# A change to a kernel

A Trainium2 kernel in Tile. Each change is traced through the code before it is run; then its result is given, and at the end why.

## The reference

~~~python
import jax, jax.numpy as jnp
from jax import lax
import numpy as np
D_MODEL = 1024
BATCH = 1
SEQ = 512
DEPTH = 1
N_META = 16
FOX_HEAD_DIM = 128
FOX_WIDTH = D_MODEL
FOX_HEADS = FOX_WIDTH // FOX_HEAD_DIM
FOX_BLOCK = 128
MLSTM_WIDTH = 2 * D_MODEL
MLSTM_HEADS = 4
MLSTM_V_DIM = MLSTM_WIDTH // MLSTM_HEADS
MLSTM_QK_DIM = MLSTM_V_DIM // 2
MLSTM_CHUNK = 128
CONV_WIDTH = 4
EPS = 1e-6
SPLIT_SIZES = (
    FOX_WIDTH, FOX_WIDTH, FOX_WIDTH,
    FOX_HEADS,
    FOX_WIDTH,
    2 * MLSTM_HEADS * MLSTM_QK_DIM,
    MLSTM_WIDTH,
    MLSTM_HEADS, MLSTM_HEADS,
    MLSTM_WIDTH,
    MLSTM_WIDTH,
    D_MODEL, D_MODEL,
)
N_IN = sum(SPLIT_SIZES)
SPLIT_POINTS = tuple(int(p) for p in np.cumsum(SPLIT_SIZES)[:-1])
kernel_name = 'hybrid_fox_mlstm_block'
def rms_norm(x, gain):
    xf = x.astype(jnp.float32)
    y = xf * lax.rsqrt(jnp.mean(xf * xf, axis=-1, keepdims=True) + EPS)
    return (y * gain.astype(jnp.float32)).astype(x.dtype)
def causal_conv(x, w, b):
    y = lax.conv_general_dilated(x, w[:, None, :], window_strides=(1,),
                                 padding=[(CONV_WIDTH - 1, 0)],
                                 dimension_numbers=('NWC', 'WIO', 'NWC'),
                                 feature_group_count=x.shape[-1])
    return y + b
def forgetting_attention(q, k, v, log_f):
    L = q.shape[1]
    cum = jnp.cumsum(log_f, axis=1).transpose(0, 2, 1)
    scale = FOX_HEAD_DIM ** -0.5
    edges = [0] + list(range(N_META, L + 1, FOX_BLOCK))
    outs = []
    for s0, s1 in zip(edges[:-1], edges[1:]):
        scores = jnp.einsum('bqhd,bkhd->bhqk', q[:, s0:s1], k[:, :s1]).astype(jnp.float32) * scale
        decay = cum[:, :, s0:s1, None] - cum[:, :, None, :s1]
        causal = jnp.arange(s0, s1)[:, None] >= jnp.arange(s1)[None, :]
        p = jax.nn.softmax(jnp.where(causal, scores + decay, -jnp.inf), axis=-1)
        outs.append(jnp.einsum('bhqk,bkhd->bqhd', p.astype(v.dtype), v[:, :s1]))
    return jnp.concatenate(outs, axis=1)
def mlstm_chunk(state, chunk):
    c_mat, n_vec, m = state
    q, k, v, log_i, log_f = chunk
    T = q.shape[2]
    b = jnp.cumsum(log_f, axis=-1)
    causal = jnp.tril(jnp.ones((T, T), dtype=bool))
    log_d = jnp.where(causal, b[..., :, None] - b[..., None, :] + log_i[..., None, :], -jnp.inf)
    log_inter = b + m[..., None]
    m_t = jnp.maximum(log_inter, jnp.max(log_d, axis=-1))
    d = jnp.exp(log_d - m_t[..., None])
    inter = jnp.exp(log_inter - m_t)
    s = jnp.einsum('bhtd,bhsd->bhts', q, k) * d
    num = inter[..., None] * jnp.einsum('bhtd,bhde->bhte', q, c_mat) + jnp.einsum('bhts,bhse->bhte', s, v)
    den = inter * jnp.einsum('bhtd,bhd->bht', q, n_vec) + jnp.sum(s, axis=-1)
    h = num / jnp.maximum(jnp.abs(den), jnp.exp(-m_t))[..., None]
    b_last = b[..., -1]
    log_w = b_last[..., None] - b + log_i
    m_new = jnp.maximum(b_last + m, jnp.max(log_w, axis=-1))
    w = jnp.exp(log_w - m_new[..., None])
    decay = jnp.exp(b_last + m - m_new)
    kw = k * w[..., None]
    c_new = decay[..., None, None] * c_mat + jnp.einsum('bhsd,bhse->bhde', kw, v)
    n_new = decay[..., None] * n_vec + jnp.sum(kw, axis=2)
    return (c_new, n_new, m_new), h
def mlstm_scan(q, k, v, log_i, log_f):
    B, L, H, _ = q.shape
    n_real = L - N_META
    nc = n_real // MLSTM_CHUNK
    f32 = jnp.float32
    q, k, v = (t.astype(f32).transpose(0, 2, 1, 3) for t in (q, k, v))
    log_i, log_f = log_i.transpose(0, 2, 1), log_f.transpose(0, 2, 1)
    state = (jnp.zeros((B, H, MLSTM_QK_DIM, MLSTM_V_DIM), f32),
             jnp.zeros((B, H, MLSTM_QK_DIM), f32),
             jnp.zeros((B, H), f32))
    state, h_meta = mlstm_chunk(state, tuple(t[:, :, :N_META] for t in (q, k, v, log_i, log_f)))
    def to_chunks(t):
        t = t[:, :, N_META:]
        t = t.reshape((B, H, nc, MLSTM_CHUNK) + t.shape[3:])
        return jnp.moveaxis(t, 2, 0)
    _, h_real = lax.scan(mlstm_chunk, state, tuple(to_chunks(t) for t in (q, k, v, log_i, log_f)))
    h_real = jnp.moveaxis(h_real, 0, 2).reshape(B, H, n_real, MLSTM_V_DIM)
    return jnp.concatenate([h_meta, h_real], axis=2).transpose(0, 2, 1, 3)
def hybrid_layer(x, g_pre, g_post, w_in, b_fox_f, conv_w, conv_b, b_i, b_f, g_head, w_a, w_b, w_o):
    B, L, _ = x.shape
    h = rms_norm(x, g_pre)
    z = h @ w_in
    (fq, fk, fv, ff, fz, mqk, mv, mi, mf, mo, mz, ga, gb) = jnp.split(z, SPLIT_POINTS, axis=-1)
    log_fa = jax.nn.log_sigmoid((ff + b_fox_f).astype(jnp.float32))
    oa = forgetting_attention(fq.reshape(B, L, FOX_HEADS, FOX_HEAD_DIM),
                              fk.reshape(B, L, FOX_HEADS, FOX_HEAD_DIM),
                              fv.reshape(B, L, FOX_HEADS, FOX_HEAD_DIM), log_fa).reshape(B, L, FOX_WIDTH)
    ya = (oa * jax.nn.silu(fz)) @ w_a
    qk = jax.nn.silu(causal_conv(mqk, conv_w, conv_b))
    mq, mk = jnp.split(qk, 2, axis=-1)
    mq = mq.reshape(B, L, MLSTM_HEADS, MLSTM_QK_DIM) * (MLSTM_QK_DIM ** -0.5)
    mk = mk.reshape(B, L, MLSTM_HEADS, MLSTM_QK_DIM)
    log_ib = (mi + b_i).astype(jnp.float32)
    log_fb = jax.nn.log_sigmoid((mf + b_f).astype(jnp.float32))
    hb = mlstm_scan(mq, mk, mv.reshape(B, L, MLSTM_HEADS, MLSTM_V_DIM), log_ib, log_fb).astype(x.dtype)
    hb = jax.nn.sigmoid(mo).reshape(B, L, MLSTM_HEADS, MLSTM_V_DIM) * hb
    hb = rms_norm(hb, g_head.reshape(MLSTM_HEADS, MLSTM_V_DIM)).reshape(B, L, MLSTM_WIDTH)
    yb = (hb * jax.nn.silu(mz)) @ w_b
    merged = jax.nn.sigmoid(ga) * ya + jax.nn.sigmoid(gb) * yb
    return x + rms_norm(merged @ w_o, g_post)
def setup_inputs(seed: int = 0) -> dict:
    key = jax.random.key(seed)
    ks = jax.random.split(key, 14)
    def normal(k, shape, scale):
        return jax.random.normal(k, shape, jnp.float32) * scale
    qk_cols = 2 * MLSTM_HEADS * MLSTM_QK_DIM
    return {
        'x': normal(ks[0], (BATCH, SEQ, D_MODEL), 1.0),
        'meta_tokens': normal(ks[1], (N_META, D_MODEL), 1.0),
        'norm_pre': 1.0 + normal(ks[2], (DEPTH, D_MODEL), 0.02),
        'norm_post': 1.0 + normal(ks[3], (DEPTH, D_MODEL), 0.02),
        'w_in': normal(ks[4], (DEPTH, D_MODEL, N_IN), D_MODEL ** -0.5),
        'b_fox_f': jnp.linspace(1.0, 5.0, FOX_HEADS, dtype=jnp.float32)[None] + normal(ks[5], (DEPTH, FOX_HEADS), 0.1),
        'conv_w': normal(ks[6], (DEPTH, CONV_WIDTH, qk_cols), CONV_WIDTH ** -0.5),
        'conv_b': normal(ks[7], (DEPTH, qk_cols), 0.02),
        'b_mlstm_i': normal(ks[8], (DEPTH, MLSTM_HEADS), 0.1),
        'b_mlstm_f': jnp.linspace(3.0, 6.0, MLSTM_HEADS, dtype=jnp.float32)[None] + normal(ks[9], (DEPTH, MLSTM_HEADS), 0.1),
        'mlstm_head_norm': 1.0 + normal(ks[10], (DEPTH, MLSTM_WIDTH), 0.02),
        'w_a': normal(ks[11], (DEPTH, FOX_WIDTH, D_MODEL), FOX_WIDTH ** -0.5),
        'w_b': normal(ks[12], (DEPTH, MLSTM_WIDTH, D_MODEL), MLSTM_WIDTH ** -0.5),
        'w_o': normal(ks[13], (DEPTH, D_MODEL, D_MODEL), D_MODEL ** -0.5),
    }
def reference(x, meta_tokens, norm_pre, norm_post, w_in, b_fox_f, conv_w, conv_b,
              b_mlstm_i, b_mlstm_f, mlstm_head_norm, w_a, w_b, w_o):
    B = x.shape[0]
    meta = jnp.broadcast_to(meta_tokens[None].astype(x.dtype), (B, N_META, x.shape[-1]))
    h = jnp.concatenate([meta, x], axis=1)
    for l in range(DEPTH):
        h = hybrid_layer(h, norm_pre[l], norm_post[l], w_in[l], b_fox_f[l], conv_w[l], conv_b[l],
                         b_mlstm_i[l], b_mlstm_f[l], mlstm_head_norm[l], w_a[l], w_b[l], w_o[l])
    return h[:, N_META:]
_drawn_inputs = setup_inputs
def setup_inputs(seed=0):
    import zlib
    import numpy as np
    out = dict(_drawn_inputs(seed))
    spreads = {}
    factors = {'norm_post': 12.998, 'conv_b': 6.803, 'b_mlstm_i': 64.0, 'mlstm_head_norm': 12.426}
    for name, (base, spread) in spreads.items():
        noise = np.random.default_rng([zlib.crc32(name.encode()), seed]).standard_normal(out[name].shape)
        drawn = base * np.exp(spread * noise) if base else spread * noise
        out[name] = __import__('jax').numpy.asarray(drawn.astype(out[name].dtype))
    for name, factor in factors.items():
        out[name] = (out[name] * factor).astype(out[name].dtype)
    return out
~~~

## The kernel

This version passes the check below. Parts that the changes do not touch are left out, as marked.

~~~python
from contextlib import ExitStack
import concourse.bass as bass
import concourse.tile as tile
from concourse import mybir
from concourse.masks import make_causal_mask, make_identity
from concourse._compat import with_exitstack
F32 = mybir.dt.float32
F32R = mybir.dt.float32r
BF16 = mybir.dt.bfloat16
AF = mybir.ActivationFunctionType
ALU = mybir.AluOpType
P = 128
DM = 1024
KC = DM // P
SEQ = 512
NM = 16
# ... lines 17 to 22 stand in the diff
MD = 256
MV = 512
EPS = 1e-6
# ... lines 26 to 28 left out
C_MO, C_MZ, C_GA, C_GB = 8208, 10256, 12304, 13328
OFF = [0, 512, 896, 1152]
OFFM = 1280
NPACK = 1792
BLK = [(c, j) for c in range(NCH) for j in range(c + 1)]
# ... lines 34 to 40 stand in the diff
OFFP = [0, 256, 640, 1152]
@with_exitstack
def tile_hybrid_block(ctx: ExitStack, tc: tile.TileContext, x, meta, norm_pre, norm_post, w_in, b_fox_f,
                      conv_w, conv_b, b_i, b_f, g_head, w_a, w_b, w_o, out):
    nc = tc.nc
    V, S, G, T = nc.vector, nc.scalar, nc.gpsimd, nc.tensor
    x2, out2 = x[0], out[0]
    win, wa, wb, wo = w_in[0], w_a[0], w_b[0], w_o[0]
    dram = ctx.enter_context(tc.tile_pool(name="dram", bufs=1, space=bass.MemoryType.DRAM))
    cp = ctx.enter_context(tc.tile_pool(name="const", bufs=1))
    wp = ctx.enter_context(tc.tile_pool(name="wts", bufs=4))
    pa = ctx.enter_context(tc.tile_pool(name="pa", bufs=8, space=bass.MemoryType.PSUM))
    def f(ap):
        return ap.bitcast(F32)
    def psum1(name):
        return pa.tile([P, 512], F32, tag="pa", name=name)
    def banks(name, n):
        return [psum1(f"{name}_{i}") for i in range(n)]
    def line(pool, name, n=1, parts=P, **kw):
# ... lines 60 to 70 stand in the diff
    wk = ctx.enter_context(tc.tile_pool(name="work", bufs=1))
    c1 = ctx.enter_context(ExitStack())
    mw = c1.enter_context(tc.tile_pool(name="mlstm", bufs=1))
    def sb(shape, dt, tag, name, pool=None, **kw):
        n = 1
        for d in shape[1:]:
            n *= d
        size = BYTES.get(tag, 4096)
        t = (pool or wk).tile([shape[0], size // (2 if dt == BF16 else 4)], dt, tag=tag, name=name, **kw)[:, 0:n]
        if len(shape) == 3:
            t = t.rearrange("p (a b) -> p a b", a=shape[1])
        elif len(shape) == 4:
            t = t.rearrange("p (a b c) -> p a b c", a=shape[1], b=shape[2])
        return t
    wsrc = sb([P, 512], BF16, "y", "wsrc", bufs=2)
# ... lines 86 to 89 left out
    def warm_up(n):
        for _ in range(n):
            T.matmul(warm, wsrc[:, 0:P], wsrc, start=True, stop=True)
    def wload(src, k0, nk, c0, nc_, name):
        raws = []
        hk = 1024 // nc_
        for u in range(nk // hk):
            raw = wp.tile([P, hk, nc_], F32, tag="raw", bufs=4, name=f"{name}_r{u}")
            r0 = k0 + u * hk * P
# ... lines 99 to 113 stand in the diff
        return (lambda k, a, b: his[k // hk][:, k % hk, a:b]), (lambda k, a, b: los[k // hk][:, k % hk, a:b])
    def mm3(ps, ah, al, bh, bl, start, stop, **kw):
        T.matmul(ps, ah, bh, start=start, stop=False, **kw)
        T.matmul(ps, ah, bl, start=False, stop=False, **kw)
        T.matmul(ps, al, bh, start=False, stop=stop, **kw)
    def proj_t(ps, w, m):
# ... lines 120 to 129 stand in the diff
    def proj_n(ps, w, b):
        o = ps[b // 2][:, (b % 2) * 256:(b % 2) * 256 + 256]
        s0 = NM + b * P
        for k in range(KC):
            mm3(o, hh[:, k, s0:s0 + P], hl[:, k, s0:s0 + P], w[0](k, 0, 256), w[1](k, 0, 256),
                k == 0, k == KC - 1)
    def proj_wide(pn, w, pm=None):
        for k0 in range(0, KC, 2):
            for b in range(NCH):
                s0 = NM + b * P
                for k in (k0, k0 + 1):
                    mm3(pn[b], hh[:, k, s0:s0 + P], hl[:, k, s0:s0 + P], w[0](k, 0, 512), w[1](k, 0, 512),
# ... lines 142 to 155 stand in the diff
        def blk(t, i, j):
            return t[:, 4 * i:4 * i + 4, NM + 256 * j:NM + 256 * j + 256]
        t = {}
        def cut(i, l):
            hi = sb([P, 4, 256], F32R, f"t{i}h", f"t{i}h", mw)
            S.activation(hi, l, AF.Copy)
            lo = sb([P, 4, 256], F32R, f"t{i}l", f"t{i}l", mw)
            V.tensor_tensor(lo, l, f(hi), ALU.subtract)
            t[i] = hi, lo
        def diff(o, a, b):
            V.tensor_tensor(o, f(blk(hh, *a)), f(blk(hh, *b)), ALU.subtract)
            V.tensor_tensor(o, o, f(blk(hl, *a)), ALU.add)
            V.tensor_tensor(o, o, f(blk(hl, *b)), ALU.subtract)
# ... lines 169 to 172 left out
        V.scalar_tensor_tensor(l2, l1, -1.0, f(blk(hh, 1, 1)), ALU.mult, ALU.subtract)
        V.tensor_tensor(l2, l2, f(blk(hl, 1, 1)), ALU.subtract)
# ... lines 175 to 177 left out
        V.tensor_tensor(l4, l2, f(blk(hh, 1, 0)), ALU.add)
        V.tensor_tensor(l4, l4, f(blk(hl, 1, 0)), ALU.add)
# ... lines 180 to 184 left out
        TB["b11"] = blk(hh, 0, 0), blk(hl, 0, 0)
        TB["b21"] = blk(hh, 1, 0), blk(hl, 1, 0)
        TB["b22"] = blk(hh, 1, 1), blk(hl, 1, 1)
# ... lines 188 to 196 stand in the diff
        (r0,), (r1,) = (wload(win, 512 * i, 4, c0, 256, f"{name}{i}")[0] for i in range(2))
        a, b = slice(0, P), slice(P, 2 * P)
        o = {"a11": split(r0[:, :, a], f"{name}a", ("whs", "wls"), mw, 2)}
        G.tensor_tensor(r0[:, :, a], r0[:, :, a], r0[:, :, b], ALU.add)
        G.tensor_tensor(r0[:, :, b], r0[:, :, b], r1[:, :, b], ALU.add)
        x, y = split(r0, f"{name}b")
        o["s3"], o["s1"] = (x[:, :, a], y[:, :, a]), (x[:, :, b], y[:, :, b])
        x, y = split(r1, f"{name}c")
        o["a12"], o["a22"] = (x[:, :, a], y[:, :, a]), (x[:, :, b], y[:, :, b])
        V.tensor_tensor(r1[:, :, b], r0[:, :, a], r1[:, :, b], ALU.add)
        V.tensor_tensor(r1[:, :, a], r1[:, :, a], r1[:, :, b], ALU.add)
        x, y = split(r1, f"{name}d")
        o["s4"], o["s2"] = (x[:, :, a], y[:, :, a]), (x[:, :, b], y[:, :, b])
        return o
    def st_wide(c0, name):
        a11, a21, a12, a22 = (wload(win, 512 * i, 4, c0 + 256 * j, 256, f"{name}{i}{j}")[0][0]
                              for i in range(2) for j in range(2))
        o = {"a11": split(a11, f"{name}a")}
        G.tensor_tensor(a11, a11, a21, ALU.add)
        G.tensor_tensor(a21, a21, a22, ALU.add)
# ... lines 217 to 225 left out
    def st_products(o, units):
        begun = set()
        def prod(d, w, t):
            (wh_, wl_), (th, tl) = o[w], TB[t]
            for m, (wz, yx, _, ts) in enumerate(units):
                bank = wz if d in "WZ" else yx
                dst = bank[:, 0:256] if d in "WY" else bank[:, 256:512]
                first = (m, d in "WZ") not in begun
                begun.add((m, d in "WZ"))
                for k in range(4):
                    st, sp = first and k == 0, k == 3
                    if ts is None:
                        mm3(dst, wh_[:, k, :], wl_[:, k, :], th[:, k, :], tl[:, k, :], st, sp, skip_group_check=True)
                    else:
                        mm3(dst, th[:, k, ts], tl[:, k, ts], wh_[:, k, :], wl_[:, k, :], st, sp, skip_group_check=True)
        def halves(bank):
            return bank.rearrange("p (s n) -> p s n", s=2)
        prod("X", "a11", "b11")
        prod("Y", "s3", "t3")
        for wz, yx, snap, _ in units:
            S.activation(snap[:, 0:2], halves(yx), AF.Copy)
        prod("Z", "s1", "t1")
        prod("W", "a12", "b21")
        for wz, yx, snap, _ in units:
            S.activation(snap[:, 3], wz[:, 256:512], AF.Copy)
        prod("Y", "a22", "t4")
        prod("X", "s2", "t2")
        for wz, yx, snap, _ in units:
            S.activation(snap[:, 2], yx[:, 256:512], AF.Copy)
        prod("Z", "s4", "b22")
        for wz, yx, snap, _ in units:
            V.tensor_tensor(yx[:, 256:512], snap[:, 0], yx[:, 256:512], ALU.subtract)
            V.tensor_tensor(halves(yx), halves(yx), snap[:, 2:4], ALU.subtract)
        for wz, yx, snap, _ in units:
            V.tensor_tensor(halves(wz), halves(wz), snap[:, 1:3], ALU.add)
# ... lines 261 to 265 left out
    for u in range(2):
        T.matmul(pgs[u], ones1, g1[:, u * 512:u * 512 + 512], start=True, stop=True)
    wg_raw = sb([P, KC, 16], F32, "t3l", "wg_raw", mw)
    def gate_load(q, i):
        rows = slice(i * 512, i * 512 + 512)
        for o, c in ((0, C_FF), (8, C_MI)):
            q.dma_start(wg_raw[:, 4 * i:4 * i + 4, o:o + 8], win[rows, c:c + 8].rearrange("(k p) n -> p k n", p=P))
    gate_load(nc.scalar, 1)
    xs = []
    for b in range(NCH):
# ... lines 276 to 278 left out
        if b == 0:
            load0 = wload(win, 0, KC, C_MV, 256, "wv00")
        elif b == 1:
            gate_load(nc.sync, 0)
    xm = sb([NM, 2, 512], F32, "qk0l", "xm")
    nc.sync.dma_start(xm, meta.rearrange("t (u d) -> t u d", u=2))
    xs.append((xm, NM))
    pin = tc.keep_in_program_order
    rstd = []
    def stat_part(b):
        xt, n = xs[b]
# ... lines 290 to 296 stand in the diff
                                       scale=1.0, scalar=0.0, accum_out=ss))
            pin(V.tensor_tensor(ss, ss, half, ALU.add))
# ... lines 299 to 305 stand in the diff
        xt, n = xs[b]
        for u in range(2):
            xu = xt[:, u, :]
            gain = pgs[u] if b < 2 else gpre[:, u, :]
            pin(V.scalar_tensor_tensor(xu, xu, rstd[b][:n], gain[:n], ALU.mult, ALU.mult))
    def turn_half(b, u):
        xt, n = xs[b]
        ps = psum1(f"tr{b}_{u}")
        pv = ps.rearrange("p (k t) -> p k t", k=4)[:, :, 0:n]
        for k in range(4):
            T.transpose(pv[:, k, :], xt[:, u, k * P:k * P + P], ident[:n, :n])
        return pv
    def hi_half(b, u, pv):
        n = xs[b][1]
        t0 = NM + b * P if b < NCH else 0
        dst = hh[:, u * 4:u * 4 + 4, t0:t0 + n]
        pin(S.activation(dst, pv, AF.Copy))
        return dst
    def lo_half(b, u, pv, dst):
        n = xs[b][1]
        t0 = NM + b * P if b < NCH else 0
        pin(V.tensor_tensor(hl[:, u * 4:u * 4 + 4, t0:t0 + n], pv, f(dst), ALU.subtract))
# ... lines 328 to 331 left out
    def v_tiles(h):
        vh = sb([P, NCH, MV + 16], F32R, "vh", f"vh{h}")[:, :, 0:MV + 2]
# ... lines 334 to 342 stand in the diff
        o = u * 256
        for i in range(2):
            pv = ps[i].rearrange("p (b n) -> p b n", b=2)
            dst = vh[:, 2 * i:2 * i + 2, o:o + 256]
            S.activation(dst, pv, AF.Copy)
            V.tensor_tensor(vl[:, 2 * i:2 * i + 2, o:o + 256], pv, f(dst), ALU.subtract)
        pm = psum1(f"pvm{h}{u}")
        proj_m(pm[:, 0:256], w)
        v_meta(vm[:, o:o + 256], pm[:, 0:256])
    def v_chunk(h, u):
        return wchunk(win, 0, KC, C_MV + h * MV + u * 256, 256, f"wv{h}{u}")
    def v_split(vh, vl, vm, pn, pm):
        for b in range(NCH):
            S.activation(vh[:, b, 0:MV], pn[b], AF.Copy)
            V.tensor_tensor(vl[:, b, 0:MV], pn[b], f(vh[:, b, 0:MV]), ALU.subtract)
        v_meta(vm[:, 0:MV], pm)
    def v_part(h):
        v = v_tiles(h)
        w = wchunk(win, 0, KC, C_MV + h * MV, MV, f"wv{h}")
        pn = banks(f"pv{h}", NCH)
        pm = psum1(f"pvm{h}")
        proj_wide(pn, w, pm)
        v_split(*v, pn, pm)
        return v
    NG = 272
    raws, hk, _, _ = load0
# ... lines 369 to 408 left out
    for b in range(NCH):
# ... lines 410 to 415 left out
        s0 = NM + b * P
        for k in range(KC):
            if k == KC // 2:
                norm_part(b + 1)
            mm3(pv0[b][:, 0:NG], hh[:, k, s0:s0 + P], hl[:, k, s0:s0 + P], w0[0](k, 0, NG), w0[1](k, 0, NG),
# ... lines 421 to 423 left out
    w_first = [wsplit(lq, pin)]
    b_fr = line(cp, "b_fr", parts=12)
    b_ir = line(cp, "b_ir", parts=12)
# ... lines 427 to 431 left out
    stg = ybf[:, 7 * L + 2 * P:7 * L + 3 * P]
    V.memset(stg, 0.0)
    nc.sync.dma_start(stg[0:64, :], conv_w[0].rearrange("j (m p) -> (j m) p", p=P))
# ... lines 435 to 444 stand in the diff
    G.memset(mask_t, 0.0)
    G.affine_select(out=mask_t, in_=mask_t, compare_op=ALU.is_ge, fill=-BIG, base=0,
                    pattern=[[1, P]], channel_multiplier=-1)
    gn = sb([P, NCH + 1, 24], F32, "t1l", "gn", mw)
    V.memset(gn[:, :, 12:20], 0.0)
    v0 = v_tiles(0)
    vh, vl, vm = v0
    for b in range(NCH):
        pg = pv0[b]
        for d, o, n in ((0, 256, 8), (8, 268, 4), (20, 264, 4)):
            V.tensor_copy(gn[:, b, d:d + n], pg[:, o:o + n])
        S.activation(vh[:, b, 0:256], pg[:, 0:256], AF.Copy)
        V.tensor_tensor(vl[:, b, 0:256], pg[:, 0:256], f(vh[:, b, 0:256]), ALU.subtract)
    pf, pi, pm2 = psum1("pgf"), psum1("pgi"), psum1("pgm")
    def gate_rows(bs):
        for b in bs:
            T.transpose(pf[0:12, b * P:b * P + P], gn[:, b, 0:12], ident)
            T.transpose(pi[0:12, b * P:b * P + P], gn[:, b, 12:24], ident)
    gate_rows(range(3))
# ... lines 464 to 470 stand in the diff
    for i in range(2):
        T.transpose(pm2[0:12, i * P:i * P + P], gn[:, NCH, i * 12:i * 12 + 12], ident)
    pst = psum1("gct")
    T.transpose(pst[:, 0:P], stg, ident)
    V.tensor_copy(gc, pst[:, 0:96])
    fx, gi, e, y1, ln, bc, mx = (ybf[0:12, i * L:i * L + L] for i in range(7))
    ones = y1
    gms = ybf[0:12, 7 * L:7 * L + 2 * P].rearrange("p (i t) -> p i t", i=2)
    V.tensor_copy(gms, pm2[0:12, 0:2 * P].rearrange("p (i t) -> p i t", i=2))
    S.activation(fx[:, NM:L], pf[0:12, :], AF.Identity, bias=b_fr)
    V.scalar_tensor_tensor(fx[:, 0:NM], gms[:, 0, 0:NM], b_fr, gms[:, 0, 64:64 + NM], ALU.add, ALU.add)
    V.tensor_scalar(gi[:, NM:L], pi[0:12, :], b_ir, None, ALU.add)
    V.scalar_tensor_tensor(gi[:, 0:NM], gms[:, 1, 0:NM], b_ir, gms[:, 1, 64:64 + NM], ALU.add, ALU.add)
    S.activation(e, fx, AF.Abs)
    S.activation(e, e, AF.Exp, scale=-1.0)
    V.tensor_scalar(y1, e, 1.0, None, ALU.add)
    S.activation(ln, y1, AF.Ln)
    V.scalar_tensor_tensor(y1, y1, -1.0, e, ALU.add, ALU.subtract)
    V.scalar_tensor_tensor(ln, fx, 0.0, ln, ALU.min, ALU.subtract)
    V.tensor_tensor(ln, ln, y1, ALU.add)
    lf = ln
    G.memset(ones, 1.0)
    edges = [0] + [NM + c * P for c in range(NCH + 1)]
    for s0, s1 in zip(edges[:-1], edges[1:]):
        V.tensor_tensor_scan(bc[:, s0:s1], ones[:, s0:s1], lf[:, s0:s1], 0.0, ALU.mult, ALU.add)
    a = gi
    V.tensor_tensor(a, gi, bc, ALU.subtract)
    ac = sb([12, NCH, L], F32, "big_h", "ac")
    for c in range(NCH):
        k0, k1 = NM + c * P, NM + (c + 1) * P
        V.tensor_scalar(ac[:, c, 0:k0], ac[:, c - 1, 0:k0] if c else a[:, 0:k0], bc[:, k0 - 1:k0], None, ALU.add)
        V.tensor_copy(ac[:, c, k0:k1], a[:, k0:k1])
    mp = line(cp, "mp", NCH, 12)
    V.tensor_tensor_scan(mx[:, 0:NM], a[:, 0:NM], a[:, 0:NM], 0.0, ALU.max, ALU.max)
    for c in range(NCH):
        k0, k1 = NM + c * P, NM + (c + 1) * P
# ... lines 507 to 524 left out
    def columns():
# ... lines 526 to 529 left out
        for c in range(NCH):
            T.transpose(pcv[:, NB + c, :], mr[:, c, :], ident[0:12, 0:12])
            T.transpose(pcv[:, NB + NCH + c, :], mt[:, c * P:(c + 1) * P], ident[0:12, 0:12])
        V.tensor_copy(col[:, 0:NB + NCH, :], pcv[:, 0:NB + NCH, :])
        S.activation(col[:, NB + NCH:, :], pcv[:, NB + NCH:, :], AF.Exp, scale=-1.0)
    def decay(h):
        nm = sb([P, SEQ], F32, "y", f"nm{h}", bufs=2)
        nc.sync.dma_start(nm, d_nm[8 + h:9 + h, :].to_broadcast([P, SEQ]))
        dm = sb([P, NCH, P], F32, "y", f"dm{h}", bufs=2)
        G.tensor_tensor(dm, nm.rearrange("p (c t) -> p c t", c=NCH),
                        mask_t.unsqueeze(1).to_broadcast([P, NCH, P]), ALU.add)
# ... lines 541 to 546 left out
        for c in range(NCH):
            S.activation(w[:, OFFM + c * P:OFFM + (c + 1) * P], nm[:, c * P:(c + 1) * P], AF.Exp,
                         bias=col[:, NB + c, 8 + h:9 + h])
        return w
    def conv_part(h, which):
        w = w_first[which] if h == 0 else wsplit(conv_load(h, which))
        z = sb([P, 2, L + 3], F32, "w", f"z{which}{h}")
        G.memset(z[:, :, 0:3], 0.0)
        n = SEQ if which == 0 else L
# ... lines 556 to 571 stand in the diff
            ys.append(y)
        for m in range(2):
            mi = which * 8 + h * 2 + m
            y = ys[m]
            for j in range(3):
                V.scalar_tensor_tensor(y[:, t0:L], z[:, m, t0 + j:L + j], gc[:, j * 16 + mi:j * 16 + mi + 1],
                                       y[:, t0:L], ALU.mult, ALU.add)
            sg = sb([P, L], F32, "vm" if h else "t4l", f"sg{which}{h}{m}", wk if h else mw)
            S.activation(sg[:, t0:L], y[:, t0:L], AF.Sigmoid)
            V.scalar_tensor_tensor(y[:, t0:L], y[:, t0:L], MD ** -0.5 if which == 0 else 1.0, sg[:, t0:L],
                                   ALU.mult, ALU.mult)
            S.activation(hi[:, m, :], y[:, t0:L], AF.Copy)
            V.tensor_tensor(lo[:, m, :], y[:, t0:L], f(hi[:, m, :]), ALU.subtract)
        return hi, lo
    def score_part(h, q, k, w):
        qh, ql = q
        kh, kl = k
        kr2 = sb([P, 2, 2, P], F32R, "y", f"kr{h}", bufs=2)
        krh, krl = kr2[:, 0], kr2[:, 1]
        for kr, ks in ((krh, kh), (krl, kl)):
            for d in range(2):
                G.tensor_copy(kr[:, d, :].rearrange("p (g t) -> p g t", g=4),
                              f(ks[:, d, 0:32]).unsqueeze(1).to_broadcast([P, 4, 32]))
        wh = sb([P, NPACK], F32R, "big_h", f"wh{h}")
        wl = sb([P, NPACK], F32R, "big_l", f"wl{h}")
        for j in range(NCH + 1):
            n = SEQ - j * P if j < NCH else SEQ
            t0 = SEQ - n
            o = OFF[j] if j < NCH else OFFM
            ps = psum1(f"ps{h}{j}")
            for d in range(2):
                if j < NCH:
                    s0 = NM + j * P
# ... lines 605 to 612 left out
            else:
                V.tensor_tensor(wh[96:128, o:o + n], w[96:128, o:o + n], f(wh[96:128, o:o + n]), ALU.subtract)
        return wh, wl
    def mo_plain(h):
        so = yb[:, 4:8, :]
        w = wchunk(win, 0, KC, C_MO + h * MV, MV, f"wo{h}")
        pn = banks(f"po{h}", NCH)
        proj_wide(pn, w)
        for b in range(NCH):
            S.activation(so[:, b, :], pn[b], AF.Sigmoid)
        return so
    def mo_part(h):
        so = sb([P, NCH, MV], F32, "w", f"so{h}")
        pn = banks(f"po{h}", NCH)
        snaps = [so.rearrange("p s (m n) -> p m s n", m=2)[:, m] for m in range(2)]
        units = [(pn[m], pn[2 + m], snaps[m], slice(m * P, m * P + P)) for m in range(2)]
        st_products(st_wide(C_MO + h * MV, f"wo{h}"), units)
        dry = line(wk, f"dry{h}", 1, tag="ss", bufs=8)
        pin(S.activation(dry, mhalf, AF.Sigmoid))
        for i in (1, 0):
            for m in range(2):
                dst = so[:, :, i * 256:i * 256 + 256].rearrange("p (s m) n -> p m s n", m=2)[:, m]
                S.activation(dst, units[m][i].rearrange("p (s n) -> p s n", s=2), AF.Sigmoid)
        return so
# ... lines 637 to 644 stand in the diff
            mi = 80 + h * 4 + u * 2 + m
            V.scalar_tensor_tensor(g[:, m, :], ps[m], gc[:, mi:mi + 1], g[:, m, :], ALU.mult, ALU.mult)
        return g
    def value_part(h, wpk, v, so, hts, chunks):
        wh, wl = wpk
        vh, vl, vm = v
        for c in chunks:
            pn = (psum1(f"pna{h}{c}"), psum1(f"pnb{h}{c}"))
            for u in (1, 0):
                o, n = u * 256, 256 + 2 * u
                for j in range(c + 1):
                    s0 = OFF[j] + (c - j) * P
# ... lines 657 to 663 stand in the diff
            V.tensor_tensor(r, pn[1][:, 256:257], r, ALU.max)
            V.reciprocal(r, r)
            if c % 2:
                ht2 = sb([P, 2, MV], F32, ("qk0h", "qk0l")[c // 2], f"ht{h}{c}")
            ht = ht2[:, c % 2, :]
            for u in range(2):
                V.scalar_tensor_tensor(ht[:, u * 256:u * 256 + 256], pn[u][:, 0:256], r,
                                       so[:, c, u * 256:u * 256 + 256], ALU.mult, ALU.mult)
            junk = sb([P, MV], BF16, "y", f"mjunk{h}{c}", bufs=2)
# ... lines 673 to 679 stand in the diff
    def turn_part(h, hts, gz):
        bh = sb([P, 4, SEQ], F32R, "big_h", f"bh{h}")
        bl = sb([P, 4, SEQ], F32R, "big_l", f"bl{h}")
        for c in range(NCH):
            pt = psum1(f"pht{h}{c}")
            pv = pt.rearrange("p (e t) -> p e t", e=4)
            for e_ in range(4):
                T.transpose(pv[:, e_, :], hts[c][:, e_ * P:(e_ + 1) * P], ident)
            y = sb([P, 4, P], F32, "y", f"yt{h}{c}", bufs=2)
            for u in range(2):
                V.tensor_tensor(y[:, 2 * u:2 * u + 2, :], pv[:, 2 * u:2 * u + 2, :], gz[u][:, :, c * P:(c + 1) * P], ALU.mult)
            S.activation(bh[:, :, c * P:(c + 1) * P], y, AF.Copy)
            V.tensor_tensor(bl[:, :, c * P:(c + 1) * P], y, f(bh[:, :, c * P:(c + 1) * P]), ALU.subtract)
        return bh, bl
    def wb_part(h, b):
        bh, bl = b
        for u in range(2):
            w = wchunk(wb, h * MV, 4, u * 512, 512, f"wb{h}{u}")
            for m2 in range(2):
# ... lines 699 to 704 left out
                for i in range(2):
                    dst = yb[:, u * 4 + m2 * 2 + i, :]
                    if h == 0:
                        V.tensor_copy(dst, ps[i])
                    else:
# ... lines 710 to 716 stand in the diff
        q = conv_part(h, 0)
        if h == 0:
            w1 = v_chunk(0, 1)
# ... lines 720 to 725 stand in the diff
            v = v0
            ps = banks("pv01", 2)
            for b in range(NCH):
                proj_n(ps, w1, b)
            v_end(0, v, 1, w1, ps)
            columns()
            w = decay(0)
        else:
# ... lines 734 to 746 stand in the diff
        pend = (h, hts, gz)
    def fq_part(p):
        w = wchunk(win, 0, KC, C_FQ + p * 256, 256, f"wfq{p}")
        ps = banks(f"pfq{p}", 2)
        for m in range(2):
            proj_t(ps[m], w, m)
# ... lines 753 to 755 left out
        for m in range(2):
            S.activation(qh[:, m, :], ps[m], AF.Copy, scale=s)
            V.scalar_tensor_tensor(ql[:, m, :], ps[m], s, f(qh[:, m, :]), ALU.mult, ALU.subtract)
        return qh, ql
    def fk_part(p):
        w = wchunk(win, 0, KC, C_FK + p * 256, 256, f"wfk{p}")
        kh = sb([P, 2, L], F32R, "qk1h", f"fkh{p}")
        kl = sb([P, 2, L], F32R, "qk1l", f"fkl{p}")
# ... lines 764 to 773 stand in the diff
        vh = sb([P, NCH, 512], F32R, "vh", f"fvh{p}")
        vl = sb([P, NCH, 512], F32R, "vl", f"fvl{p}")
        vm = sb([P, 512], F32R, "vm", f"fvm{p}")
        pn = banks(f"pfv{p}", NCH)
        pm = psum1(f"pfvm{p}")
        proj_wide(pn, w, pm)
        v_split(vh, vl, vm, pn, pm)
        return vh, vl, vm
    def fz_part(p):
        w = wchunk(win, 0, KC, C_FZ + p * 256, 256, f"wfz{p}")
        ps = banks(f"pfz{p}", 2)
        for m in range(2):
            proj_t(ps[m], w, m)
        sz = sb([P, 2, SEQ], F32, "sz", f"fsz{p}", gp)
# ... lines 788 to 791 left out
    def gb_part(u):
        w = wchunk(win, 0, KC, C_GB + u * 256, 256, f"wgb{u}")
        ps = banks(f"pgb{u}", 2)
        for m in range(2):
            proj_t(ps[m], w, m)
# ... lines 797 to 800 left out
    def prob_part(p, m, q, k):
        h = 2 * p + m
        qh, ql = q
        kh, kl = k
        ab = sb([P, NA], F32, ("ab0", "ab1")[m], f"ab{h}", gp)
        nc.sync.dma_start(ab, d_na[h:h + 1, :].to_broadcast([P, NA]))
        pn = sb([P, NPACK], F32, "w", f"pn{h}")
# ... lines 808 to 830 left out
    def ptr_part(p, m, pn):
# ... lines 832 to 834 left out
        ptm = sb([P, SEQ], F32R, "ptm", f"ptm{h}", gp)
        pmt = psum1(f"pmt{h}")
        for c in range(NCH):
            o = OFFP[c]
            pt = psum1(f"pt{h}{c}")
            for j in range(c + 1):
                T.transpose(pt[:, j * P:(j + 1) * P], pn[:, o + P + j * P:o + P + (j + 1) * P], ident)
            T.transpose(pmt[:, c * P:(c + 1) * P], pn[:, o:o + P], ident)
            pv = pt[:, 0:(c + 1) * P].rearrange("p (j t) -> p j t", t=P)
            dst = pth[:, 0:c + 1, c * P:(c + 1) * P]
            S.activation(dst, pv, AF.Copy)
            V.tensor_tensor(ptl[:, 0:c + 1, c * P:(c + 1) * P], pv, f(dst), ALU.subtract)
        S.activation(ptm, pmt, AF.Copy)
        V.tensor_tensor(ptm[96:128, :], pmt[96:128, :], f(ptm[96:128, :]), ALU.subtract)
        return pth, ptl, ptm
    def fout_part(p, m, pt, v, sz):
        h = 2 * p + m
        pth, ptl, ptm = pt
        vh, vl, vm = v
        ps = psum1(f"pfo{h}")
        d0 = (h % 4) * P
        d1 = d0 + P
        for j in range(NCH):
            t0 = j * P
# ... lines 859 to 865 stand in the diff
        gl = sb([P, 4, SEQ], F32R, tags[1], f"gl{i}")
        S.activation(gh, go[:, 4 * i:4 * i + 4, :], AF.Copy)
        V.tensor_tensor(gl, go[:, 4 * i:4 * i + 4, :], f(gh), ALU.subtract)
        return gh, gl
    def ga_part(u, dst):
        w = wchunk(win, 0, KC, C_GA + u * 256, 256, f"wga{u}")
        ps = banks(f"pga{u}", 2)
        for m in range(2):
            proj_t(ps[m], w, m)
# ... lines 875 to 878 left out
    tail = None
    bt = turn_part(*pend)
# ... lines 881 to 887 stand in the diff
    for p in range(FH // 2):
        if p:
# ... lines 890 to 916 left out
    for u in range(2):
        gpost.append(sb([P, 512], F32, "y", f"gpost{u}", bufs=2))
        nc.sync.dma_start(gpost[u], norm_post[0:1, u * 512:u * 512 + 512].to_broadcast([P, 512]))
    xr = gp.tile([P, NCH, DM], F32, tag="go", name="xr")
    nc.sync.dma_start(xr, x2.rearrange("(b p) n -> p b n", p=P))
    mh_, ml_ = [], []
    for u, (t, pool) in enumerate((("qk0{}", wk), ("qk1{}", wk), ("ab{}", gp), ("s{}", gp))):
        th, tl = (t.format(x) for x in (("01", "01", "01", ("z", "gb"))[u] if u > 1 else "hl"))
# ... lines 925 to 927 left out
    for u in range(4):
        sa = sa0 if u == 0 else sa1 if u == 1 else ga_part(u, sa2)
        w2 = wchunk(wa, 0, KC, u * 256, 256, f"wa{u}")
        py = banks(f"pya{u}", 2)
# ... lines 932 to 937 left out
            V.tensor_tensor(sa[:, m, :], py[m], sa[:, m, :], ALU.mult)
        V.tensor_tensor(sa, sa, yb[:, 2 * u:2 * u + 2, :], ALU.add)
# ... lines 940 to 946 stand in the diff
        V.tensor_tensor(og[:, b, c0:c0 + n], ps, gpost[c0 // 512][:, c0 % 512:c0 % 512 + n], ALU.mult)
    w = wchunk(wo, 0, KC, 0, 512, "wo_0")
    pn = banks("pout", NCH)
    for k0 in range(0, KC, 2):
        for b in range(NCH):
            for k in (k0, k0 + 1):
                mm3(pn[b], mh_[k // 2][:, k % 2, b * P:(b + 1) * P],
                    ml_[k // 2][:, k % 2, b * P:(b + 1) * P], w[0](k, 0, 512), w[1](k, 0, 512), k == 0, k == KC - 1)
# ... lines 955 to 961 stand in the diff
                mm3(ps[:, 0:256], mh_[k // 2][:, k % 2, b * P:(b + 1) * P], ml_[k // 2][:, k % 2, b * P:(b + 1) * P],
# ... lines 963 to 969 stand in the diff
                    cs = slice(i * 512, i * 512 + 512)
                    V.scalar_tensor_tensor(og[:, b, cs], og[:, b, cs], rs, xr[:, b, cs], ALU.mult, ALU.add)
                    nc.sync.dma_start(out2[b * P:(b + 1) * P, cs], og[:, b, cs])
            elif u == 2:
                V.tensor_reduce(opre[:, b:b + 1], oss[:, b, 0:2], axis=mybir.AxisListType.X, op=ALU.add)
                V.tensor_scalar(opre[:, b:b + 1], opre[:, b:b + 1], 1.0 / DM, EPS, ALU.mult, ALU.add)
_INS = ["x", "meta_tokens", "norm_pre", "norm_post", "w_in", "b_fox_f", "conv_w", "conv_b", "b_mlstm_i",
        "b_mlstm_f", "mlstm_head_norm", "w_a", "w_b", "w_o"]
_OUT = ((1, 512, 1024), "float32")
def kernel(**inputs):
# ... lines 980 to 985 left out
    arrays, args = {}, []
    for name in _INS:
        a = _np.ascontiguousarray(inputs[name])
        arrays[f"in_{name}_dram"] = a
        args.append(nc.dram_tensor(f"in_{name}_dram", a.shape, _mybir.dt.from_np(a.dtype), kind="ExternalInput").ap())
    args.append(nc.dram_tensor("out_0_dram", _OUT[0], _mybir.dt.from_np(_np.dtype(_OUT[1])), kind="ExternalOutput").ap())
# ... lines 992 to 995 left out
~~~

## The check

Each version is built for the chip and then run in the instruction-level simulator with its race detector on. The run must end, and the outputs must be finite and agree with the reference within bounds. A version can fail by a data race, a semaphore race, a deadlock, NaN or inf, wrong values, a read of memory that it has not written, or a refusal by the build. The simulator fills memory that was never written with NaN and refuses most reads of bytes that still belong to an earlier tile. Tile gives a tile its slot at its first write; tiles of one tag take their slots in the order in which the code first writes them, while other ready work may be reordered; a deadlock over slots is found when the kernel is built.

## Change 1, to the kernel above

~~~diff
--- before.py
+++ after.py
@@ -17,6 +17,7 @@
 L = NM + SEQ
 HL = L // 2
 NCH = SEQ // P
+HALVES = ((0, 256), (256, L - 256))
 FH = 8
 FD = 128
 MH = 4
@@ -34,7 +35,7 @@
 NB = len(BLK)
 OFFA = [0, 144, 416, 816]
 NA = 1344
-BYTES = {"w": 8192, "y": 2304, "vm": 2560, "ptm": 2048, "ab0": 5632, "ab1": 5632, "whs": 2048, "wls": 2048,
+BYTES = {"w": 8192, "y": 2304, "vm": 2560, "ptm": 2048, "ab0": 5632, "ab1": 5632, "whs": 2560, "wls": 2560, "whi": 4608, "wlo": 4608,
          **{f"qk{i}{x}": 4608 for i in range(2) for x in "hl"}, **{f"v{x}": 8704 for x in "hl"},
          **{f"big_{x}": 8704 for x in "hl"}}
 LP = 640
@@ -60,11 +61,12 @@
         return pool.tile([parts, -(-n // 16) * 16], F32, name=name, **kw)[:, 0:n]
     ident = cp.tile([P, 224], F32, name="ident")[:, 0:P]
     make_identity(nc, ident)
-    hh = cp.tile([P, KC, LP], F32R, name="hh")[:, :, 0:L]
+    MP = LP - L
+    hhm = cp.tile([P, KC, LP], F32R, name="hh")
+    hh, hm = hhm[:, :, 0:L], hhm[:, :, L:LP]
     hl = cp.tile([P, KC, LP], F32R, name="hl")[:, :, 0:L]
     mhalf = line(cp, "mhalf")
     G.memset(mhalf, -0.5)
-    hm = cp.tile([P, KC, P], F32R, name="hm")
     yb = cp.tile([P, KC, SEQ], F32, name="yb")
     gc = cp.tile([P, 96], F32, name="gc")
     col = line(cp, "col", (NB + 2 * NCH) * 12).rearrange("p (b r) -> p b r", r=12)
@@ -99,15 +101,19 @@
             nc.sync.dma_start(raw, src[r0:r0 + hk * P, c0:c0 + nc_].rearrange("(k p) n -> p k n", p=P))
             raws.append(raw)
         return raws, hk, nc_, name
-    def wchunk(*args):
-        return wsplit(wload(*args))
-    def wsplit(load, pin=lambda i: i):
+    def wchunk(*args, **kw):
+        return wsplit(wload(*args), **kw)
+    def part(tag, shape, name, even, pool=None, **kw):
+        n, o = shape[1] * shape[2], 112 if even else 0
+        t = (pool or wp).tile([P, BYTES[tag] // 4], F32R, tag=tag, name=name, **kw)
+        return t[:, o:o + n].rearrange("p (k n) -> p k n", k=shape[1])
+    def wsplit(load, pin=lambda i: i, even=False):
         his, los = [], []
         raws, hk, nc_, name = load
         for u, raw in enumerate(raws):
-            hi = wp.tile([P, hk, nc_], F32R, tag="whi", name=f"{name}_h{u}")
+            hi = part("whi", [P, hk, nc_], f"{name}_h{u}", even)
             pin(S.activation(hi, raw, AF.Copy))
-            lo = wp.tile([P, hk, nc_], F32R, tag="wlo", name=f"{name}_l{u}")
+            lo = part("wlo", [P, hk, nc_], f"{name}_l{u}", even)
             pin(V.tensor_tensor(lo, raw, f(hi), ALU.subtract))
             his.append(hi)
             los.append(lo)
@@ -120,10 +126,8 @@
         for k in range(KC):
             mm3(ps, w[0](k, m * P, m * P + P), w[1](k, m * P, m * P + P),
                 hh[:, k, NM:L], hl[:, k, NM:L], k == 0, k == KC - 1)
-    def proj_t_all(ps, w, m, t0=0):
-        n = (L - t0) // 2
-        for u in range(2):
-            s0 = t0 + u * n
+    def proj_t_all(ps, w, m):
+        for u, (s0, n) in enumerate(HALVES):
             for k in range(KC):
                 mm3(ps[u][:, 0:n], w[0](k, m * P, m * P + P), w[1](k, m * P, m * P + P),
                     hh[:, k, s0:s0 + n], hl[:, k, s0:s0 + n], k == 0, k == KC - 1)
@@ -142,14 +146,14 @@
                         k == 0, k == KC - 1)
             if pm is not None:
                 for k in (k0, k0 + 1):
-                    T.matmul(pm, hm[:, k, :], w[0](k, 0, 512), start=(k == 0), stop=False)
-                    T.matmul(pm, hm[:, k, :], w[1](k, 0, 512), start=False, stop=(k == KC - 1))
+                    T.matmul(pm[0:MP], hm[:, k, :], w[0](k, 0, 512), start=(k == 0), stop=False)
+                    T.matmul(pm[0:MP], hm[:, k, :], w[1](k, 0, 512), start=False, stop=(k == KC - 1))
     def proj_m(ps, w, n=256):
         for k in range(KC):
-            T.matmul(ps, hm[:, k, :], w[0](k, 0, n), start=(k == 0), stop=False)
-            T.matmul(ps, hm[:, k, :], w[1](k, 0, n), start=False, stop=(k == KC - 1))
+            T.matmul(ps[0:MP], hm[:, k, :], w[0](k, 0, n), start=(k == 0), stop=False)
+            T.matmul(ps[0:MP], hm[:, k, :], w[1](k, 0, n), start=False, stop=(k == KC - 1))
     def v_meta(vm, ps):
-        S.activation(vm, ps, AF.Copy)
+        S.activation(vm[0:MP], ps[0:MP], AF.Copy)
         V.tensor_tensor(vm[32:64, :], ps[32:64, :], f(vm[32:64, :]), ALU.subtract)
     TB = {}
     def st_tokens():
@@ -188,9 +192,9 @@
     def split(src, name, tags=("whi", "wlo"), pool=None, bufs=None):
         kw = {} if bufs is None else {"bufs": bufs}
         shape = [P, src.shape[1], src.shape[2]]
-        hi = (pool or wp).tile(shape, F32R, tag=tags[0], name=f"{name}_h", **kw)
+        hi = part(tags[0], shape, f"{name}_h", True, pool, **kw)
         S.activation(hi, src, AF.Copy)
-        lo = (pool or wp).tile(shape, F32R, tag=tags[1], name=f"{name}_l", **kw)
+        lo = part(tags[1], shape, f"{name}_l", True, pool, **kw)
         V.tensor_tensor(lo, src, f(hi), ALU.subtract)
         return hi, lo
     def st_narrow(c0, name):
@@ -290,7 +294,7 @@
         junk = sb([P, 2, 512], BF16, "vh", f"junk{b}")
         ss = line(wk, f"ss{b}", 1, tag="ss", bufs=8)
         if b == 0:
-            half = line(wk, "ss_half", 1, tag="rs", bufs=7)
+            half = line(wk, "ss_half", 1, tag="rs", bufs=8)
             junk2 = sb([P, 512], BF16, "y", "junk_half", bufs=2)
             pin(S.activation(junk[:, 0, :], xt[:, 0, :], AF.Square, accum_out=half))
             pin(V.tensor_tensor_reduce(out=junk2, in0=xt[:, 1, :], in1=xt[:, 1, :], op0=ALU.mult, op1=ALU.add,
@@ -299,7 +303,7 @@
         else:
             pin(S.activation(junk[:n], xt, AF.Square, accum_out=ss[:n]))
         pin(V.tensor_scalar(ss[:n], ss[:n], 1.0 / DM, EPS, ALU.mult, ALU.add))
-        rs = line(wk, f"rs{b}", 1, tag="rs", bufs=7)
+        rs = line(wk, f"rs{b}", 1, tag="rs", bufs=8)
         pin(G.tensor_tensor(rs[:n], ss[:n], mhalf[:n], ALU.pow))
         rstd.append(rs)
     def scale_part(b):
@@ -334,9 +338,9 @@
         vl = sb([P, NCH, MV + 16], F32R, "vl", f"vl{h}")[:, :, 0:MV + 2]
         vm = sb([P, MV + 16], F32R, "vm", f"vm{h}")[:, 0:MV + 2]
         G.memset(f(vh[:, :, MV:MV + 2]), 1.0)
-        G.memset(f(vm[:, MV:MV + 2]), 0.0)
+        G.memset(f(vm[0:MP, MV:MV + 2]), 0.0)
         G.memset(f(vm[0:32, MV:MV + 2]), 1.0)
-        G.memset(f(vm[96:128, MV:MV + 2]), 1.0)
+        G.memset(f(vm[96:MP, MV:MV + 2]), 1.0)
         return vh, vl, vm
     def v_end(h, v, u, w, ps):
         vh, vl, vm = v
@@ -435,10 +439,10 @@
     nc.sync.dma_start(stg[64:80, :], conv_b[0].rearrange("(m p) -> m p", p=P))
     nc.sync.dma_start(stg[80:96, :], g_head[0].rearrange("(m p) -> m p", p=P))
     pin(G.memset(f(hm), 0.0))
-    hmv = hm.rearrange("p k (g t) -> p k g t", g=4)
-    S.activation(hmv[:, :, 3, 0:NM], f(hh[:, :, 0:NM]), AF.Copy)
-    V.tensor_copy(hmv[:, :, 0:2, 0:NM], f(hh[:, :, 0:NM]).unsqueeze(2).to_broadcast([P, KC, 2, NM]))
-    G.tensor_copy(hmv[:, :, 2, 0:NM], f(hl[:, :, 0:NM]))
+    hmv = hm[:, :, 0:64].rearrange("p k (g t) -> p k g t", g=2)
+    S.activation(hm[:, :, 96:96 + NM], f(hh[:, :, 0:NM]), AF.Copy)
+    V.tensor_copy(hmv[:, :, :, 0:NM], f(hh[:, :, 0:NM]).unsqueeze(2).to_broadcast([P, KC, 2, NM]))
+    G.tensor_copy(hm[:, :, 64:64 + NM], f(hl[:, :, 0:NM]))
     mask_q = cp.tile([P, P], F32, name="mask_q")
     make_causal_mask(nc, mask_q, mask_val=BIG)
     mask_t = cp.tile([P, P], F32, name="mask_t")
@@ -464,7 +468,7 @@
     pm = psum1("pvm00")
     proj_m(pm[:, 0:NG], w0, NG)
     for d, s, n in ((0, 256, 8), (8, 268, 4), (20, 264, 4)):
-        V.tensor_copy(gn[:, NCH, d:d + n], pm[:, s:s + n])
+        V.tensor_copy(gn[0:MP, NCH, d:d + n], pm[0:MP, s:s + n])
     v_meta(vm[:, 0:256], pm[:, 0:256])
     w_first.append(wsplit(lk, pin))
     gate_rows(range(3, NCH))
@@ -556,16 +560,13 @@
         t0 = L - n
         hi = sb([P, 2, n], F32R, f"qk{which}h", f"qkh{which}{h}")
         lo = sb([P, 2, n], F32R, f"qk{which}l", f"qkl{which}{h}")
-        tz = 12 if which == 0 else 0
-        nz = (L - tz) // 2
         ys = []
         for m in range(2):
             mi = which * 8 + h * 2 + m
             ps = banks(f"pqk{which}{h}{m}", 2)
-            proj_t_all(ps, w, m, tz)
+            proj_t_all(ps, w, m)
             y = sb([P, L], F32, "y", f"y{which}{h}{m}", bufs=2)
-            for u in range(2):
-                c0 = tz + u * nz
+            for u, (c0, nz) in enumerate(HALVES):
                 S.activation(z[:, m, 3 + c0:3 + c0 + nz], ps[u][:, 0:nz], AF.Copy)
                 S.activation(y[:, c0:c0 + nz], ps[u][:, 0:nz], AF.Identity,
                              bias=gc[:, 64 + mi:65 + mi], scale=gc[:, 48 + mi:49 + mi])
@@ -637,8 +638,14 @@
     def mz_part(h, u):
         g = sb([P, 2, SEQ], F32, ("qk1h", "qk1l")[u], f"gz{h}{u}")
         ps = banks(f"pz{h}{u}", 2)
-        snap = g.rearrange("p a (b n) -> p (a b) n", b=2)
-        st_products(st_narrow(C_MZ + h * MV + u * 256, f"wz{h}{u}"), [(ps[0], ps[1], snap, None)])
+        c0 = C_MZ + h * MV + u * 256
+        if h or u:
+            snap = g.rearrange("p a (b n) -> p (a b) n", b=2)
+            st_products(st_narrow(c0, f"wz{h}{u}"), [(ps[0], ps[1], snap, None)])
+        else:
+            w = wchunk(win, 0, KC, c0, 256, f"wz{h}{u}")
+            for m in range(2):
+                proj_t(ps[m], w, m)
         for m in range(2):
             S.activation(g[:, m, :], ps[m], AF.Sigmoid)
         for m in range(2):
@@ -657,7 +664,7 @@
                     T.matmul(pn[u][:, 0:n], wh[:, s0:s0 + P], vh[:, j, o:o + n], start=(j == 0), stop=False)
                     T.matmul(pn[u][:, 0:256], wh[:, s0:s0 + P], vl[:, j, o:o + 256], start=False, stop=False)
                     T.matmul(pn[u][:, 0:n], wl[:, s0:s0 + P], vh[:, j, o:o + n], start=False, stop=False)
-                T.matmul(pn[u][:, 0:n], wh[:, OFFM + c * P:OFFM + (c + 1) * P], vm[:, o:o + n],
+                T.matmul(pn[u][:, 0:n], wh[0:MP, OFFM + c * P:OFFM + (c + 1) * P], vm[0:MP, o:o + n],
                          start=False, stop=True)
             r = line(wk, f"r{h}{c}", 1, tag="r", bufs=4)
             V.tensor_scalar(r, pn[1][:, 256:257], -1.0, col[:, NB + NCH + c, 8 + h:9 + h], ALU.mult, ALU.max)
@@ -673,7 +680,7 @@
             ss = line(wk, f"mss{h}{c}", 1, tag="ss", bufs=8)
             S.activation(junk, ht, AF.Square, accum_out=ss)
             V.tensor_scalar(ss, ss, 1.0 / MV, EPS, ALU.mult, ALU.add)
-            rs = line(wk, f"mrs{h}{c}", 1, tag="rs", bufs=7)
+            rs = line(wk, f"mrs{h}{c}", 1, tag="rs", bufs=8)
             G.tensor_tensor(rs, ss, mhalf, ALU.pow)
             V.tensor_scalar(ht, ht, rs, None, ALU.mult)
             hts[c] = ht
@@ -710,7 +717,6 @@
                         V.tensor_tensor(dst, ps[i], dst, ALU.add)
     pend = None
     tokens = st_tokens()
-    next(tokens)
     for h in range(MH):
         if pend is not None:
             bt = turn_part(*pend)
@@ -720,6 +726,8 @@
         k = conv_part(h, 1)
         if h:
             w = decay(h)
+        else:
+            next(tokens)
         if pend is not None:
             wb_part(pend[0], bt)
         if h == 0:
@@ -734,13 +742,14 @@
             v = v_part(h)
         if h == 0:
             so = mo_plain(0)
-            next(tokens, None)
             wpk = score_part(h, q, k, w)
         else:
             wpk = score_part(h, q, k, w)
             so = mo_part(h)
         hts, gz = [None] * NCH, []
         value_part(h, wpk, v, so, hts, (3, 2))
+        if h == 0:
+            next(tokens, None)
         gz.append(mz_part(h, 0))
         value_part(h, wpk, v, so, hts, (1, 0))
         gz.append(mz_part(h, 1))
@@ -764,10 +773,10 @@
         for m in range(2):
             ps = banks(f"pfk{p}{m}", 2)
             proj_t_all(ps, w, m)
-            for u in range(2):
-                hv = kh[:, m, u * HL:u * HL + HL]
-                S.activation(hv, ps[u][:, 0:HL], AF.Copy)
-                V.tensor_tensor(kl[:, m, u * HL:u * HL + HL], ps[u][:, 0:HL], f(hv), ALU.subtract)
+            for u, (c0, n) in enumerate(HALVES):
+                hv = kh[:, m, c0:c0 + n]
+                S.activation(hv, ps[u][:, 0:n], AF.Copy)
+                V.tensor_tensor(kl[:, m, c0:c0 + n], ps[u][:, 0:n], f(hv), ALU.subtract)
         return kh, kl
     def fv_part(p):
         w = wchunk(win, 0, KC, C_FV + p * 256, 512, f"wfv{p}")
@@ -859,7 +868,7 @@
             T.matmul(ps[:, t0:SEQ], vh[:, j, d0:d1], pth[:, j, t0:SEQ], start=(j == 0), stop=False)
             T.matmul(ps[:, t0:SEQ], vh[:, j, d0:d1], ptl[:, j, t0:SEQ], start=False, stop=False)
             T.matmul(ps[:, t0:SEQ], vl[:, j, d0:d1], pth[:, j, t0:SEQ], start=False, stop=False)
-        T.matmul(ps, vm[:, d0:d1], ptm, start=False, stop=True)
+        T.matmul(ps, vm[0:MP, d0:d1], ptm[0:MP], start=False, stop=True)
         V.tensor_tensor(go[:, h, :], ps, sz[:, m, :], ALU.mult)
     def gsplit(i, tags):
         gh = sb([P, 4, SEQ], F32R, tags[0], f"gh{i}")
@@ -881,7 +890,6 @@
     q = fq_part(0)
     c1.close()
     gp = ctx.enter_context(tc.tile_pool(name="fox", bufs=1))
-    oss = line(gp, "oss", NCH * 3).rearrange("p (b i) -> p b i", i=3)
     go = gp.tile([P, FH, SEQ], F32, tag="go", name="go")
     k = fk_part(0)
     wb_part(MH - 1, bt)
@@ -940,7 +948,8 @@
         S.activation(mh_[u], sa, AF.Copy)
         V.tensor_tensor(ml_[u], sa, f(mh_[u]), ALU.subtract)
     og = yb.rearrange("p (b u) t -> p b (u t)", b=NCH)
-    opre = line(cp, "opre", NCH)
+    ost = line(cp, "ost", NCH * 4)
+    oss, opre = ost[:, 0:NCH * 3].rearrange("p (b i) -> p b i", i=3), ost[:, NCH * 3:]
     def out_end(ps, b, c0, n, i):
         ojunk = sb([P, n], BF16, "vm", f"ojunk{c0}{b}")
         S.activation(ojunk, ps, AF.Square, accum_out=oss[:, b, i:i + 1])
@@ -955,7 +964,7 @@
     for b in range(NCH):
         out_end(pn[b], b, 0, 512, 0)
     for u in (2, 3):
-        w = wchunk(wo, 0, KC, u * 256, 256, f"wo{u}")
+        w = wchunk(wo, 0, KC, u * 256, 256, f"wo{u}", even=True)
         for b in range(NCH):
             ps = psum1(f"pout{u}{b}")
             for k in range(KC):
@@ -963,7 +972,7 @@
                     w[0](k, 0, 256), w[1](k, 0, 256), k == 0, k == KC - 1)
             out_end(ps[:, 0:256], b, u * 256, 256, u - 1)
             if u == 3:
-                rs = line(wk, f"ors{b}", 1, tag="rs", bufs=7)
+                rs = line(wk, f"ors{b}", 1, tag="rs", bufs=8)
                 V.scalar_tensor_tensor(rs, oss[:, b, 2:3], 1.0 / DM, opre[:, b:b + 1], ALU.mult, ALU.add)
                 G.tensor_tensor(rs, rs, mhalf, ALU.pow)
                 for i in range(2):
~~~

### Trace

1. The hunks, in order.
- `HALVES = ((0, 256), (256, 272))`, since L = 528.
- `BYTES`: `whs`, `wls` go from 2048 to 2560; `whi`, `wlo` get 4608.
- `MP = 640 - 528 = 112`; `hm` becomes columns 528:640 of tile `hh`; the separate [128, 8, 128] `hm` tile goes.
- `part` allocates whole-tag tiles and returns a view at element 0 or 112; `wsplit` and `split` use it.
- `proj_t_all` uses `HALVES`.
- `proj_wide`, `proj_m`, `v_meta` work on partitions 0:112.
- Tag `rs` goes to `bufs=8` in four places.
- The `v_tiles` memsets stop at partition 112.
- The fill of `hm` is rewritten for width 112.
- The copy into `gn[0:MP, NCH, ...]` covers 112 partitions.
- `conv_part` drops `tz` and uses `HALVES`.
- `mz_part(0, 0)` takes the plain `proj_t` path.
- The meta matmuls in `value_part` and `fout_part` contract over 112 rows.
- Both `next(tokens)` calls move later.
- `fk_part` uses `HALVES`.
- `oss` moves from pool `gp` into `ost` in `cp`, together with `opre`.
- `wo2`, `wo3` use `even=True`.

2. Do the `part` views fit? A `whi` tile has 4608 / 4 = 1152 elements. `wload` gives hk × nc_ = 1024, as 4 × 256 or 2 × 512. With the offset the view ends at 112 + 1024 = 1136 ≤ 1152. A `whs` tile has 640 elements; `r0[:, :, a]` is 4 × 128 = 512, ending at 624 ≤ 640. The offset is 448 bytes, a multiple of the element size. Readers get only the returned view, which `S.activation(hi, ...)` and `V.tensor_tensor(lo, ...)` write in full. `wsplit(lq, pin)` still binds `pin` by position.

3. Space per partition. `whi` and `wlo` grow by at most 512 × 4 × 2 = 4096 bytes. `whs` and `wls` grow by 512 × 2 × 2 = 2048. `rs` gains one 64-byte line. Removing `hm` frees 8 × 128 × 4 = 4096. `ost` is 16 floats, the padded size `opre` already had. Net growth is at most about 2.1 KiB. The total cannot be formed, because several tile lines are left out.

4. Is `hm` written before it is read, and laid out as before? `G.memset(f(hm), 0.0)` zeroes columns 0:112 for each k. `hmv` views 0:64 as two groups of 32, and `hh[:, :, 0:NM]` lands at 0:16 and 32:48. `hl` lands at 64:80 and the ScalarE copy at 96:112. These are the old groups 0 to 3; only the zero columns 112:128 are gone. Source columns 0:16 and destination columns 528 onward are disjoint within the shared tile, and `hh` readers stop at column 528.

5. Meta matmul outputs. `T.matmul(ps[0:MP], hm[:, k, :], ...)` has 112 stationary columns and writes PSUM partitions 0:112, which touches all four quadrants. `start=(k == 0)` opens the group. Partitions 112:128 of `pm` keep old data. The readers of `pm` are `v_meta`, on `ps[0:MP]` and `ps[32:64, :]`, and the `gn` copy, on `pm[0:MP, s:s + n]`. All three stay inside the written rows.

6. Readers of `vm`. `value_part` reads `vm[0:MP, o:o + n]`; for u = 1 that is columns 256:514. Columns 0:512 come from `v_meta`, rows 0:112. Columns 512:514 come from the memsets: 0 on 0:112, then 1 on 0:32 and 96:112. `fout_part` reads `vm[0:MP, d0:d1]` against `ptm[0:MP]`, and both are written. The dropped rows 112:128 of `vm` held products of zero `hm` columns. The exception is the ones column, where the matching `wh` rows depend on `decay` and `score_part` lines that are left out.

7. Readers of `gn[:, NCH, :]`. `gn` is [128, 5, 24] under tag `t1l`. Its writers are these:
- `V.memset(gn[:, :, 12:20], 0.0)` covers all partitions, columns 12:20 only.
- The loop over b = 0..3 writes `gn[:, b, d:d + n]` on all partitions.
- For index 4, `V.tensor_copy(gn[0:MP, NCH, d:d + n], pm[0:MP, s:s + n])` writes columns 0:8, 8:12 and 20:24 on partitions 0:112.

The reader is unchanged: `T.transpose(pm2[0:12, i * P:i * P + P], gn[:, NCH, i * 12:i * 12 + 12], ident)`. For i = 0 it reads columns 0:12 on partitions 0:128. For i = 1 it reads columns 12:24, of which 20:24 come from the narrowed copy. Who writes `gn[112:128, 4, 0:12]`? The code between the `gn` allocation and the transpose is printed or stands in the diff, and no line there does. The old copy covered these rows and was narrowed without the transpose. The read covers 16 partitions × 12 columns for i = 0 and 16 × 4 for i = 1 that tile `gn` never wrote.

8. Where do those bytes go? They land in `pm2` columns 112:128 and 240:256. `V.tensor_copy(gms, pm2[0:12, 0:2 * P]...)` copies them onward. The arithmetic uses only `gms[:, i, 0:NM]` and `gms[:, i, 64:64 + NM]`, so a pure data move keeps them away from the output. The Trainium skill, "TensorE: Matmul & The Clock Gate", describes the transpose as a matmul against identity; whether a NaN row spreads through the zero entries, the Trainium skill does not say. Whether an earlier tile held the `t1l` slot depends on lines left out. If one did, the read is of stale bytes, and the check refuses most such reads. If none did, it is a read of unwritten memory, which the check lists as a failure. The read occurs on every schedule.

9. `HALVES` in the projections. Trip u = 0 covers tokens 0:256 and u = 1 covers 256:528, with 272 ≤ 512 columns in one bank. `z[:, m, 3:259]` and `z[:, m, 259:531]` fill L + 3 = 531 columns together with the memset of 0:3. `y` is written over 0:528, and 2112 bytes fit the 2304 of tag `y`. For `which == 0` the reads start at t0 = 16. `kh` and `kl` are covered over 0:528.

10. The moved `next(tokens)` calls. The first now follows `conv_part(0, 1)`, after the `sg` tiles on `t4l`. The second follows `value_part(..., (3, 2))`. The first user of `TB` is now `mz_part(0, 1)`, since `mz_part(0, 0)` is plain, and it comes after both calls. The yield points and scratch tiles of `st_tokens` are left out, so slot order there cannot be traced. All of it comes after the transpose of step 7 in program order.

11. The plain `mz_part(0, 0)` path: `proj_t(ps[m], w, m)` fills a whole bank with `start` at k = 0, and the Sigmoid overwrites `g[:, m, :]` fully. In `ost`, `oss` takes elements 0:12 and `opre` takes 12:16. `out_end` writes i = 0, then u - 1 = 1 and 2. The reduce at u = 2 reads 0:2, and index 2 is read at u = 3 after its write. All four `rs` uses agree on `bufs=8`.

12. Weighing. A refusal at build, over space or slots, would come first, but no printed line shows one: growth is small and steps 3 and 10 cannot be completed. The fault of step 7 is certain and comes early, in the gate setup before head 0. NaN spreading from the same read is second, and a pass is possible only if the unused NaN columns are tolerated. The forecast is a failure at the transpose of `gn[:, NCH, 0:12]`, which reads partitions 112:128 that `gn` never wrote.

Verdict before the run: it reads memory that it has not written, or goes out of bounds (chance of passing: 14 in 100).

### Result

The version produced NaN or inf.

~~~text
NonfiniteError: pgm_425 has 256 nan elements, 8.333333333333332%
~~~

## Trying a fix

Step 7 found this fault. The message's 256 NaN elements are its 16 partitions × (12 + 4) columns of `gn`, seen transposed in `pgm`, and 8.33% is 256 of 12 × 256. The repair here defines all 128 rows of `gn[:, NCH, :]` before the copies of `pm`.

~~~diff
--- before.py
+++ after.py
@@ -452,4 +452,5 @@
     gn = sb([P, NCH + 1, 24], F32, "t1l", "gn", mw)
     V.memset(gn[:, :, 12:20], 0.0)
+    V.memset(gn[:, NCH, :], 0.0)
     v0 = v_tiles(0)
     vh, vl, vm = v0
~~~

The added memset gives rows 112:128 the zeros that the full-width copy used to bring, and the three copies into `gn[0:MP, NCH, ...]` overwrite their columns afterwards, so `pgm` should be finite everywhere that `gms` copies. No tile or slot is added. The remaining risk is a second fault that this early stop hid: the moved `next(tokens)` calls, or a left-out reader of the narrowed rows. That weighs moderately. Chance of passing: 81 in 100.

The patched version passed the check.

The run confirms that defining `gn[:, NCH, :]` in full removes the NaN, and the rest of the change passed with it; the patched version was not run on a chip. The patch cures the fault and keeps the 112-row copies. It adds one small memset before them, most of whose bytes they overwrite. In the simulator's run the NaN stayed in columns that no later arithmetic reads, so there the memset changes no value that the output uses; it makes the bytes that are read defined. A memset of `gn[96:128, NCH, :]` in the same place would also define the missing rows.

## Why change 1 failed

The rule that decides the case is the check's: memory that was never written holds NaN, and NaN in what a copy reads fails the version even where no arithmetic uses the copied columns. Before the change the copy into `gn[:, NCH, d:d + n]` covered all 128 partitions, and that protected the transposes. Whether stale non-finite rows would spread in a chip's transpose was not run.

The trace in hindsight. Step 7 decided it: it found the unwritten rows and columns of `gn`. Step 12 missed in the place: it forecast a failure at the first transpose, but the message names the output tile `pgm`, and its count needs both transposes to have run. The verdict missed in the kind too: it named a read of unwritten memory or out of bounds, and the run reported NaN. The result settles step 8's doubts for the simulator: the read was not refused as stale, the bytes were NaN, they did not spread, and the unused columns were not tolerated. Steps 3, 6 and 10 rested partly on left-out lines; the patched version keeps their code and passed, so those doubts close for the check.

To carry over. When a change narrows the partitions a copy writes, list every reader of that tile, unchanged transposes included, and compare its partition range with the new write. Unwritten rows that are only moved and never used can still fail this check, here as NaN once a copy reads the transposed rows.
